# Overflow-expert path on the Pool engine: gathers issued one block earlier, marker operations split into two columns, and an added wait on the ScalarE queue before expert rows are read back

A Trainium2 kernel in raw Bass, reviewed for correctness before it was run.

## The reference

~~~python
import math, functools
import jax, jax.numpy as jnp
from jax import lax
import numpy as np
D_MODEL = 1024
BATCH = 1
SEQ = 128
DEPTH = 2
DEC_BATCH = 1
DEC_SEQ = 256
PAST_LEN = 128
GRID_W = 64
Q_BLOCK = 128
EPS = 1e-6
ROPE_THETA = 10000.0
N_EVEN = (DEPTH + 1) // 2
N_ODD = DEPTH // 2
N_MOD = 6
HY_DIM = D_MODEL // 2
HY_ORDER = 2
FILT_EMB = 33
FILT_BANDS = (FILT_EMB - 1) // 2
FILT_HIDDEN = 64
HY_MIN_DECAY = math.log(1e-2) / 1.5
HY_MAX_DECAY = math.log(1e-2) / 0.3
GQA_HEADS = 8
GQA_KV_HEADS = 2
GQA_HEAD_DIM = 64
GQA_Q = GQA_HEADS * GQA_HEAD_DIM
GQA_KV = GQA_KV_HEADS * GQA_HEAD_DIM
EVEN_IN = (HY_ORDER + 1) * HY_DIM + GQA_Q + 2 * GQA_KV
EVEN_OUT = HY_DIM + GQA_Q
MLA_HEADS = 16
MLA_NOPE_DIM = 64
MLA_ROPE_DIM = 32
MLA_QK_DIM = MLA_NOPE_DIM + MLA_ROPE_DIM
MLA_V_DIM = 64
MLA_Q_RANK = 256
MLA_KV_RANK = 128
ODD_IN = MLA_Q_RANK + MLA_KV_RANK + MLA_ROPE_DIM
ODD_OUT = MLA_HEADS * MLA_V_DIM
N_EXPERTS = 16
N_GROUPS = 4
EXPERTS_PER_GROUP = N_EXPERTS // N_GROUPS
TOP_K = 2
D_EXPERT = 256
kernel_name = 'hybrid_diffusion_hyena_gqa_mla_moe_step'
def _rmsnorm(x, g):
    xf = x.astype(jnp.float32)
    y = xf * lax.rsqrt(jnp.mean(xf * xf, axis=-1, keepdims=True) + EPS)
    return (y * g.astype(jnp.float32)).astype(x.dtype)
def _grid_positions(n):
    rows = n // GRID_W
    row = jnp.repeat(jnp.arange(rows, dtype=jnp.int32), GRID_W)
    col = jnp.tile(jnp.arange(GRID_W, dtype=jnp.int32), rows)
    return row, col
def _rope_axis(x, pos):
    npair = x.shape[-1] // 2
    freqs = ROPE_THETA ** (-jnp.arange(npair, dtype=jnp.float32) / npair)
    ang = pos.astype(jnp.float32)[:, None] * freqs[None, :]
    cos = jnp.cos(ang)[None, :, None, :]
    sin = jnp.sin(ang)[None, :, None, :]
    xf = x.astype(jnp.float32)
    x1, x2 = xf[..., :npair], xf[..., npair:]
    return jnp.concatenate([x1 * cos - x2 * sin, x2 * cos + x1 * sin], axis=-1).astype(x.dtype)
def _rope_2d(x):
    row, col = _grid_positions(x.shape[1])
    half = x.shape[-1] // 2
    return jnp.concatenate([_rope_axis(x[..., :half], row), _rope_axis(x[..., half:], col)], axis=-1)
def _rope_tail(x, n_pass):
    return jnp.concatenate([x[..., :n_pass], _rope_2d(x[..., n_pass:])], axis=-1)
def _attend(q, k, v):
    b, lq, h, dh = q.shape
    hkv = k.shape[2]
    grp = h // hkv
    nb = lq // Q_BLOCK
    qb = q.reshape(b, nb, Q_BLOCK, hkv, grp, dh).transpose(1, 0, 2, 3, 4, 5)
    kf = k.astype(jnp.float32)
    vf = v.astype(jnp.float32)
    scale = dh ** -0.5
    def one_block(qblk):
        s = jnp.einsum('bqkgd,bskd->bkgqs', qblk.astype(jnp.float32), kf) * scale
        p = jax.nn.softmax(s, axis=-1)
        return jnp.einsum('bkgqs,bskd->bqkgd', p, vf)
    o = lax.map(one_block, qb)
    o = o.transpose(1, 0, 2, 3, 4, 5).reshape(b, lq, h, v.shape[-1])
    return o.astype(q.dtype)
def _short_conv3(u, w, b):
    zero = jnp.zeros_like(u[:, :1])
    prev = jnp.concatenate([zero, u[:, :-1]], axis=1)
    nxt = jnp.concatenate([u[:, 1:], zero], axis=1)
    return w[0] * prev + w[1] * u + w[2] * nxt + b
def _hyena_spectrum(n, w1, b1, w2, b2, w3, b3, freq):
    f32 = jnp.float32
    t01 = jnp.linspace(0.0, 1.0, n, dtype=f32)
    w = (2.0 * math.pi / n) * jnp.arange(n, dtype=f32)
    bands = jnp.linspace(1e-4, FILT_BANDS - 1, FILT_BANDS, dtype=f32)
    z = jnp.concatenate([t01[:, None], jnp.cos(w[:, None] * bands[None, :]),
                         -jnp.sin(w[:, None] * bands[None, :])], axis=-1)
    fr = freq.astype(f32)
    h = jnp.sin(fr * (z @ w1.astype(f32) + b1.astype(f32)))
    h = jnp.sin(fr * (h @ w2.astype(f32) + b2.astype(f32)))
    h = (h @ w3.astype(f32) + b3.astype(f32)).reshape(n, HY_ORDER, 2, HY_DIM)
    deltas = jnp.abs(jnp.linspace(HY_MIN_DECAY, HY_MAX_DECAY, HY_DIM, dtype=f32))
    h = h * jnp.exp(-t01[:, None] * deltas[None, :])[:, None, None, :]
    h_fwd, h_bwd = h[:, :, 0], h[:, :, 1]
    filt2n = jnp.concatenate([h_fwd, jnp.zeros((1, HY_ORDER, HY_DIM), f32), h_bwd[:0:-1]], axis=0)
    filt2n = filt2n * lax.rsqrt(jnp.sum(filt2n * filt2n, axis=0, keepdims=True) + EPS)
    return jnp.fft.rfft(filt2n, axis=0)
def _hyena(u, conv_w, conv_b, spec, bias):
    n = u.shape[1]
    uc = _short_conv3(u, conv_w, conv_b)
    v, x1, x2 = jnp.split(uc, HY_ORDER + 1, axis=-1)
    def long_conv(z, spec_o, b_o):
        zf = z.astype(jnp.float32)
        y = jnp.fft.irfft(jnp.fft.rfft(zf, n=2 * n, axis=1) * spec_o[None], n=2 * n, axis=1)[:, :n]
        return y + b_o.astype(jnp.float32) * zf
    z = x1.astype(jnp.float32) * long_conv(v, spec[:, 0], bias[0])
    z = x2.astype(jnp.float32) * long_conv(z, spec[:, 1], bias[1])
    return z.astype(u.dtype)
def _moe(h, router_w, router_bias, w_gate, w_up, w_down):
    b, n, d = h.shape
    x = h.reshape(b * n, d)
    scores = jax.nn.sigmoid(jnp.dot(x.astype(jnp.float32), router_w.astype(jnp.float32)))
    sel = scores + router_bias.astype(jnp.float32)
    group_score = jnp.sum(lax.top_k(sel.reshape(-1, N_GROUPS, EXPERTS_PER_GROUP), TOP_K)[0], axis=-1)
    g_best = jnp.argmax(group_score, axis=-1)
    in_group = (jnp.arange(N_EXPERTS) // EXPERTS_PER_GROUP)[None, :] == g_best[:, None]
    _, idx = lax.top_k(jnp.where(in_group, sel, -jnp.inf), TOP_K)
    wsel = jnp.take_along_axis(scores, idx, axis=-1)
    wsel = wsel / jnp.sum(wsel, axis=-1, keepdims=True)
    gates = jnp.sum(jax.nn.one_hot(idx, N_EXPERTS, dtype=jnp.float32) * wsel[..., None], axis=1)
    a = jnp.einsum('td,edf->tef', x, w_gate)
    up = jnp.einsum('td,edf->tef', x, w_up)
    mid = jax.nn.silu(a) * up * gates[:, :, None].astype(x.dtype)
    y = jnp.einsum('tef,efd->td', mid, w_down)
    return y.reshape(b, n, d)
def setup_inputs(seed: int = 0) -> dict:
    key = jax.random.key(seed)
    ks = iter(jax.random.split(key, 64))
    def nrm(shape, scale=1.0):
        return jax.random.normal(next(ks), shape, jnp.float32) * scale
    def gain(shape):
        return 1.0 + nrm(shape, 0.02)
    return {
        'x_prompt': nrm((BATCH, SEQ, D_MODEL)),
        'x_sample': nrm((DEC_BATCH, DEC_SEQ, D_MODEL)),
        'cache_gqa_k': nrm((DEC_BATCH, N_EVEN, PAST_LEN, GQA_KV_HEADS, GQA_HEAD_DIM)),
        'cache_gqa_v': nrm((DEC_BATCH, N_EVEN, PAST_LEN, GQA_KV_HEADS, GQA_HEAD_DIM)),
        'cache_mla_ckv': nrm((DEC_BATCH, N_ODD, PAST_LEN, MLA_KV_RANK)),
        'cache_mla_krope': nrm((DEC_BATCH, N_ODD, PAST_LEN, MLA_ROPE_DIM)),
        'c': nrm((DEC_BATCH, D_MODEL)),
        'c_ctx': nrm((D_MODEL,)),
        'norm_mix': gain((DEPTH, D_MODEL)),
        'norm_ffn': gain((DEPTH, D_MODEL)),
        'w_mod': nrm((DEPTH, D_MODEL, N_MOD * D_MODEL), 0.5 * D_MODEL ** -0.5),
        'b_mod': nrm((DEPTH, N_MOD * D_MODEL), 0.02),
        'ev_w_in': nrm((N_EVEN, D_MODEL, EVEN_IN), D_MODEL ** -0.5),
        'ev_conv_w': nrm((N_EVEN, 3, (HY_ORDER + 1) * HY_DIM), 0.5),
        'ev_conv_b': nrm((N_EVEN, (HY_ORDER + 1) * HY_DIM), 0.02),
        'ev_filt_w1': nrm((N_EVEN, FILT_EMB, FILT_HIDDEN), FILT_EMB ** -0.5),
        'ev_filt_b1': nrm((N_EVEN, FILT_HIDDEN), 0.02),
        'ev_filt_w2': nrm((N_EVEN, FILT_HIDDEN, FILT_HIDDEN), FILT_HIDDEN ** -0.5),
        'ev_filt_b2': nrm((N_EVEN, FILT_HIDDEN), 0.02),
        'ev_filt_w3': nrm((N_EVEN, FILT_HIDDEN, HY_ORDER * 2 * HY_DIM), FILT_HIDDEN ** -0.5),
        'ev_filt_b3': nrm((N_EVEN, HY_ORDER * 2 * HY_DIM), 0.02),
        'ev_filt_freq': gain((N_EVEN, FILT_HIDDEN)),
        'ev_hy_bias': nrm((N_EVEN, HY_ORDER, HY_DIM), 0.5),
        'ev_q_norm': gain((N_EVEN, GQA_HEAD_DIM)),
        'ev_k_norm': gain((N_EVEN, GQA_HEAD_DIM)),
        'ev_w_out': nrm((N_EVEN, EVEN_OUT, D_MODEL), EVEN_OUT ** -0.5),
        'od_w_in': nrm((N_ODD, D_MODEL, ODD_IN), D_MODEL ** -0.5),
        'od_q_lora_norm': gain((N_ODD, MLA_Q_RANK)),
        'od_kv_lora_norm': gain((N_ODD, MLA_KV_RANK)),
        'od_w_uq': nrm((N_ODD, MLA_Q_RANK, MLA_HEADS * MLA_QK_DIM), MLA_Q_RANK ** -0.5),
        'od_w_ukv': nrm((N_ODD, MLA_KV_RANK, MLA_HEADS * (MLA_NOPE_DIM + MLA_V_DIM)), MLA_KV_RANK ** -0.5),
        'od_q_norm': gain((N_ODD, MLA_QK_DIM)),
        'od_k_norm': gain((N_ODD, MLA_QK_DIM)),
        'od_w_out': nrm((N_ODD, ODD_OUT, D_MODEL), ODD_OUT ** -0.5),
        'router_w': nrm((D_MODEL, N_EXPERTS), D_MODEL ** -0.5),
        'router_bias': nrm((N_EXPERTS,), 0.01),
        'moe_w_gate': nrm((DEPTH, N_EXPERTS, D_MODEL, D_EXPERT), D_MODEL ** -0.5),
        'moe_w_up': nrm((DEPTH, N_EXPERTS, D_MODEL, D_EXPERT), D_MODEL ** -0.5),
        'moe_w_down': nrm((DEPTH, N_EXPERTS, D_EXPERT, D_MODEL), D_EXPERT ** -0.5),
    }
def reference(x_prompt, x_sample, cache_gqa_k, cache_gqa_v, cache_mla_ckv, cache_mla_krope, c,
              c_ctx, norm_mix, norm_ffn, w_mod, b_mod,
              ev_w_in, ev_conv_w, ev_conv_b, ev_filt_w1, ev_filt_b1, ev_filt_w2, ev_filt_b2,
              ev_filt_w3, ev_filt_b3, ev_filt_freq, ev_hy_bias, ev_q_norm, ev_k_norm, ev_w_out,
              od_w_in, od_q_lora_norm, od_kv_lora_norm, od_w_uq, od_w_ukv, od_q_norm, od_k_norm, od_w_out,
              router_w, router_bias, moe_w_gate, moe_w_up, moe_w_down):
    def modulation(cond, l):
        return jax.nn.silu(cond) @ w_mod[l] + b_mod[l]
    def even_mixer(h, i, ctx_k=None, ctx_v=None):
        b, n, _ = h.shape
        u = h @ ev_w_in[i]
        s0 = (HY_ORDER + 1) * HY_DIM
        u_hy, q, k, v = jnp.split(u, [s0, s0 + GQA_Q, s0 + GQA_Q + GQA_KV], axis=-1)
        spec = _hyena_spectrum(n, ev_filt_w1[i], ev_filt_b1[i], ev_filt_w2[i], ev_filt_b2[i],
                               ev_filt_w3[i], ev_filt_b3[i], ev_filt_freq[i])
        y_hy = _hyena(u_hy, ev_conv_w[i], ev_conv_b[i], spec, ev_hy_bias[i])
        q = _rmsnorm(q.reshape(b, n, GQA_HEADS, GQA_HEAD_DIM), ev_q_norm[i])
        k = _rmsnorm(k.reshape(b, n, GQA_KV_HEADS, GQA_HEAD_DIM), ev_k_norm[i])
        v = v.reshape(b, n, GQA_KV_HEADS, GQA_HEAD_DIM)
        if ctx_k is None:
            o = _attend(q, k, v)
        else:
            q = _rope_2d(q)
            k = _rope_2d(k)
            o = _attend(q, jnp.concatenate([ctx_k, k], axis=1), jnp.concatenate([ctx_v, v], axis=1))
        y = jnp.concatenate([y_hy, o.reshape(b, n, GQA_Q)], axis=-1) @ ev_w_out[i]
        return y, (k, v)
    def mla_kv(c_kv, k_rope, i):
        b, n, _ = c_kv.shape
        kv = (c_kv @ od_w_ukv[i]).reshape(b, n, MLA_HEADS, MLA_NOPE_DIM + MLA_V_DIM)
        k_nope, v = jnp.split(kv, [MLA_NOPE_DIM], axis=-1)
        k_pe = jnp.broadcast_to(k_rope[:, :, None, :], (b, n, MLA_HEADS, MLA_ROPE_DIM))
        k = _rmsnorm(jnp.concatenate([k_nope, k_pe], axis=-1), od_k_norm[i])
        return k, v
    def odd_mixer(h, i, ctx_ckv=None, ctx_krope=None):
        b, n, _ = h.shape
        u = h @ od_w_in[i]
        c_q, c_kv, k_rope = jnp.split(u, [MLA_Q_RANK, MLA_Q_RANK + MLA_KV_RANK], axis=-1)
        c_q = _rmsnorm(c_q, od_q_lora_norm[i])
        c_kv = _rmsnorm(c_kv, od_kv_lora_norm[i])
        q = _rmsnorm((c_q @ od_w_uq[i]).reshape(b, n, MLA_HEADS, MLA_QK_DIM), od_q_norm[i])
        k, v = mla_kv(c_kv, k_rope, i)
        if ctx_ckv is not None:
            q = _rope_tail(q, MLA_NOPE_DIM)
            k = _rope_tail(k, MLA_NOPE_DIM)
            k_c, v_c = mla_kv(ctx_ckv, ctx_krope, i)
            k = jnp.concatenate([k_c, k], axis=1)
            v = jnp.concatenate([v_c, v], axis=1)
        o = _attend(q, k, v)
        return o.reshape(b, n, ODD_OUT) @ od_w_out[i], (c_kv, k_rope)
    def layer(x, l, mod, mixer):
        sh1, sc1, g1, sh2, sc2, g2 = jnp.split(mod, N_MOD, axis=-1)
        y, aux = mixer(_rmsnorm(x, norm_mix[l]) * (1.0 + sc1) + sh1)
        x = x + g1 * y
        h = _rmsnorm(x, norm_ffn[l]) * (1.0 + sc2) + sh2
        x = x + g2 * _moe(h, router_w, router_bias, moe_w_gate[l], moe_w_up[l], moe_w_down[l])
        return x, aux
    xc = x_prompt
    st_k, st_v, st_ckv, st_kr = [], [], [], []
    for l in range(DEPTH):
        i = l // 2
        mod = modulation(c_ctx, l)
        if l % 2 == 0:
            xc, (k_c, v_c) = layer(xc, l, mod, functools.partial(even_mixer, i=i))
            st_k.append(k_c)
            st_v.append(v_c)
        else:
            xc, (ckv_c, kr_c) = layer(xc, l, mod, functools.partial(odd_mixer, i=i))
            st_ckv.append(ckv_c)
            st_kr.append(kr_c)
    y_prompt = xc
    state_gqa_k = jnp.stack(st_k, axis=1)
    state_gqa_v = jnp.stack(st_v, axis=1)
    state_mla_ckv = jnp.stack(st_ckv, axis=1)
    state_mla_krope = jnp.stack(st_kr, axis=1)
    xs = x_sample
    for l in range(DEPTH):
        i = l // 2
        mod = modulation(c, l)[:, None, :]
        if l % 2 == 0:
            mixer = functools.partial(even_mixer, i=i, ctx_k=cache_gqa_k[:, i], ctx_v=cache_gqa_v[:, i])
        else:
            mixer = functools.partial(odd_mixer, i=i, ctx_ckv=cache_mla_ckv[:, i], ctx_krope=cache_mla_krope[:, i])
        xs, _ = layer(xs, l, mod, mixer)
    y_sample = xs
    return (y_prompt, y_sample, state_gqa_k, state_gqa_v, state_mla_ckv, state_mla_krope)
_drawn_inputs = setup_inputs
def setup_inputs(seed=0):
    import zlib
    import numpy as np
    out = dict(_drawn_inputs(seed))
    spreads = {}
    factors = {'cache_gqa_v': 3.049,
     'cache_mla_ckv': 2.74,
     'cache_mla_krope': 7.827,
     'ev_filt_freq': 3.438,
     'ev_q_norm': 8.0,
     'od_q_lora_norm': 8.0,
     'od_kv_lora_norm': 2.849,
     'od_q_norm': 4.945,
     'od_k_norm': 8.0}
    for name, (base, spread) in spreads.items():
        noise = np.random.default_rng([zlib.crc32(name.encode()), seed]).standard_normal(out[name].shape)
        drawn = base * np.exp(spread * noise) if base else spread * noise
        out[name] = __import__('jax').numpy.asarray(drawn.astype(out[name].dtype))
    for name, factor in factors.items():
        out[name] = (out[name] * factor).astype(out[name].dtype)
    return out
~~~

## The kernel before

This version passed the check below.

Parts that the change does not touch are left out, as marked.

~~~python
import math
from contextlib import ExitStack
import numpy as np
import concourse.bass as bass
from concourse import mybir
F32 = mybir.dt.float32
ALU = mybir.AluOpType
ACT = mybir.ActivationFunctionType
AXX = mybir.AxisListType.X
P = 128
D = 1024
KT = D // P
NPR, NSA, PAST = 128, 256, 128
T = NPR + NSA
NT = T // P
GRP = [0, 1, 1]
EPS = 1e-6
HY = D // 2
NCH = HY // P
HID, EMB = 64, 33
QH, KVH, HD = 8, 2, 64
MH, NOPE, ROPE, VD = 16, 64, 32, 64
QK = NOPE + ROPE
QR, KVR = 256, 128
ODD_IN = QR + KVR + ROPE
HG = 4
NE, DE, NG, EPG = 16, 256, 4, 4
GRID_W = 64
RING = 9
PIECE = 2048
HALF = 64
NPAIR = NE // 2
NOVER = 11
NO_ROW = 4096
NMAIN = NE * HALF
NEARLY, CYCLES = 6, 3
EXPERT_ORDER = [(e, kind) for n in range(NE + 1) for e, kind in ((n, 0), (n, 1), (n - 1, 2)) if 0 <= e < NE]
EARLY = {}
# ... lines 39 to 41 left out
OVER_SLOT = (0, 1, 4)
TWO_PI_A = 6.28125
TWO_PI_B = float(np.float32(np.round((2 * math.pi - TWO_PI_A) * 2**20) / 2**20))
TWO_PI_C = float(2 * math.pi - TWO_PI_A - TWO_PI_B)
ROUNDER = 1.5 * 2.0**23
SIN_MAX = 3.1415925
# ... lines 48 to 50 left out
CHUNKS = {
# ... lines 52 to 57 left out
MOVED = [chunk for where in CHUNKS for chunk in CHUNKS[where] if chunk[1] not in (G1, G2)]
MODA_ORDER = [(0, 0), (0, 1), (1, 0), (1, 1)]
MLA_NORM_STEPS = 7
MLA_NORM_AT = {0: 0, 1: 1, 2: 2, 3: 3, 5: 4, 6: 5, 7: 6}
MLA_AHEAD = 3
MLA_PAIRS = [(0, 0), (0, 1), (1, 0), (2, 0), (1, 1), (2, 1)]
MLA_KEYS = (3, 1, 2)
NPAIRS = NT * QH // 2
SUMS_AT, VALUES_AT, JOIN_AT = {5: 0, 9: 1, 13: 2}, {6: 0, 10: 1}, {7: 0, 11: 1}
XT_BANKS, GU_BANKS, MT_BANKS, Y_BANKS = (0, 1), (2, 3), (4, 5), (6, 7)
def shape_constants():
# ... lines 69 to 71 left out
    c["slots"] = np.tile(np.arange(P), (P, 1))
# ... lines 73 to 76 left out
    c["tables"] = np.concatenate([np.tile(np.concatenate([below, i - 3, i - 2, 2 * (e // 2), [0, HALF]]), (P, 1)),
# ... lines 78 to 142 left out
def build_step(nc, d, o):
    y_prompt, y_sample, st_k, st_v, st_ckv, st_kr = o
    NHG = MH // HG
    B = Banks()
    BANK_M = [6, 7]
# ... lines 148 to 290 left out
    with ExitStack() as ctx:
        def sb(name, *shape):
            return ctx.enter_context(nc.sbuf_tensor(name, list(shape), F32))
        def sem(name):
            return ctx.enter_context(nc.semaphore(name))
# ... lines 296 to 313 left out
        gates = sb("gates", P, NT, 2)
        pool_mark = sb("pool_mark", 1, 2)
        meta = ctx.enter_context(nc.sbuf_tensor("meta", [1, 2, 2 + NOVER], mybir.dt.int32))
        rows_in = ctx.enter_context(nc.sbuf_tensor("rows_in", [P, 2 * NPAIR], mybir.dt.int32))
        rows_over = ctx.enter_context(nc.sbuf_tensor("rows_over", [P, NOVER + 2], mybir.dt.int32))
        row_now = ctx.enter_context(nc.sbuf_tensor("row_now", [P, 1], mybir.dt.int32))
# ... lines 320 to 333 left out
        h_rows = [nc.dram_tensor(f"h_rows{l}", [T, D], F32, kind="Internal").ap() for l in range(2)]
        mod_rows = nc.dram_tensor("mod_rows", [len(MOVED), KT, 512], F32, kind="Internal").ap()
        y_rows = nc.dram_tensor("y_rows", [2 * T, D], F32, kind="Internal").ap()
# ... lines 337 to 366 left out
        H = view(0, 2, 2, NT, HY)
# ... lines 368 to 383 left out
        Y = view(13312, NT, 2, HY)
# ... lines 385 to 428 left out
        xg = [spare[:, t, :] for t in range(NT)] + [htok[:, t, :] for t in range(NT)] + [spare[:, t, :] for t in range(2)]
        xg_over = spare[:, 2, :]
        other_row = {"start": hT[:, :, :].rearrange("p a b -> p (a b)")[:, 0:512], "gqa": view(6144, 512),
                     "ffn0": view(3840, 512), "mla": view(19508, 512), "ffn1": view(3840, 512)}
# ... lines 433 to 436 left out
        ps = [ctx.enter_context(nc.psum_tensor(f"ps{b}", [P, 512], F32)) for b in range(8)]
# ... lines 438 to 470 left out
        h_stored = sem("h_stored")
        gathered = [sem(f"gathered{c}") for c in range(NPAIR)]
        early_full = [sem(f"early_full{i}") for i in range(NEARLY)]
        early_used = sem("early_used")
        over_done, over_stored = per_layer("over_done"), per_layer("over_stored")
        over_gathered, row_ready = per_layer("over_gathered"), per_layer("row_ready")
        over_full = [per_layer(f"over_full{k}") for k in "ABC"]
        over_free = per_layer("over_free")
        xt_full = [per_layer("xt_full_a"), per_layer("xt_full_d")]
        xt_read = [per_layer("xt_read_a"), per_layer("xt_read_d")]
        gu_full, silu_ready, mid_ready = per_layer("gu_full"), per_layer("silu_ready"), per_layer("mid_ready")
# ... lines 482 to 513 left out
        def rope(eng, v, tbl, ra, rb, heads, width):
# ... lines 515 to 519 left out
            for part in range(2):
                s = sin[:, :, part, :].unsqueeze(1).broadcast_to([P, heads, 2, c])
                eng.tensor_tensor(split(rb)[:, :, :, part, :], split(v)[:, :, :, 1 - part, :], s, ALU.mult)
            eng.drain()
            return eng.tensor_tensor(v, ra, rb, ALU.add)
        def mla_column(i, r):
# ... lines 526 to 536 left out
        LOADS = {"in_cond": 2, "in_x": 2, "in_mod": 2, "in_filt": 4, "in_filt2": 2, "in_filt3": 5, "in_bias": 6,  "in_mla_w": 3, "in_dft": 8, "in_attn": 6, "in_mla": 9}
# ... lines 538 to 541 left out
        def _(sp):
# ... lines 543 to 568 left out
            def send_over(l):
                nb = blocks_of(sp, l)
                with sp.Fori(0, nb) as b:
                    expert = sp.value_load(meta[0:1, l, bass.ds(b + 1, 1)], min_val=0, max_val=NE - 1)
                    for kh in range(2):
                        if kh == 0:
# ... lines 575 to 577 left out
                        for w, which in enumerate(("moe_w_gate", "moe_w_up")):
                            src = d[which][l][bass.ds(expert, 1), :, :].rearrange("e (p j) n -> p (e j) n", j=KT)[:, 4 * kh:4 * kh + 4, :]
                            dst = early_w[:, OVER_SLOT[kh], 4 * DE * w:4 * DE * (w + 1)].rearrange("p (j n) -> p j n", n=DE)
                            sp.dma_start(dst, src).then_inc(over_full[kh][l], 16)
                    sp.wait_ge(over_done[l], b + 1)
                    src = d["moe_w_down"][l][bass.ds(expert, 1), :, :].rearrange("e (j p) n -> p (e j) n", p=P)
                    sp.dma_start(early_w[:, OVER_SLOT[2], :].rearrange("p (j n) -> p j n", n=D), src).then_inc(over_full[2][l], 16)
                return nb
            def rows_back(l, nb):
                sp.wait_ge(y_stored[0][l], 16 * (NPAIR // 2))
                sp.wait_ge(y_stored[1][l], 16 * (NPAIR // 2 - 1))
                sp.wait_ge(over_stored[l], nb * 16 + 16)
                for t in range(NT):
                    sp.dma_start(y_of[1][:, t, :], y_rows[T + P * t:T + P * t + P, :]).then_inc(y_back[t], 16)
            for i, entry in enumerate(pieces):
# ... lines 593 to 595 left out
                if i == at["after0"]:
                    nb = send_over(0)
                if i == at["in1.1"] + 1:
                    rows_back(0, nb)
                    for t in range(NT):
                        sp.wait_ge(y_back[t], 32)
# ... lines 602 to 628 left out
        def _(pool):
            pool.memset(pool_mark[:, :], 0.0)
            pool.memset(condT[:, :, :], 0.0).then_inc(cond_zero, 1)
            for l in range(2):
# ... lines 633 to 643 left out
            load(pool, in_dft, bmod[:, :], d["b_mod"].rearrange("l (c n) -> (l c) n", n=512))
            load(pool, in_attn, ropeq[:, :, :, :], d["rope_q"].rearrange("p (a b c) -> p a b c", b=2, c=HD))
            load(pool, in_attn, qkgain[:, 0, :], d["ev_q_norm"][0].partition_broadcast(P))
            load(pool, in_attn, qkgain[:, 1, :], d["ev_k_norm"][0].partition_broadcast(P))
            load(pool, in_attn, ck[:, :], d["cache_gqa_k"][0, 0].rearrange("t h e -> t (h e)"))
            load(pool, in_attn, cv[:, :], d["cache_gqa_v"][0, 0].rearrange("t h e -> t (h e)"))
            load(pool, in_attn, routb[:, :], d["router_bias"].partition_broadcast(P))
            def move_row(where, i):
                l, v, half = CHUNKS[where][i]
                if v in (G1, G2):
                    return
                n = MOVED.index((l, v, half))
                pool.wait_ge(mod_out[n % 2], 16 * (n // 2 + 1))
                if n >= 2:
                    pool.wait_ge(mod_moved[n % 2], 16 * (n // 2))
                pool.dma_start(moved(where, l, v, half).rearrange("p (r j) -> p r j", j=KT),
                               mod_rows[n].rearrange("r (p j) -> p r j", j=KT)).then_inc(mod_moved[n % 2], 16)
            for i in range(len(CHUNKS["start"])):
                move_row("start", i)
            pool.wait_ge(qk_ready, 1)
            pool.dma_start(st_k[0, 0].rearrange("t h e -> t (h e)"), qkv[:, 0, QH * HD:QH * HD + KVH * HD]).then_inc(stored, 16)
            pool.dma_start(st_v[0, 0].rearrange("t h e -> t (h e)"), qkv[:, 0, QH * HD + KVH * HD:]).then_inc(stored, 16)
            pool.wait_ge(qk_ready, NT)
            for i in range(len(CHUNKS["gqa"])):
                move_row("gqa", i)
            for l in range(2):
                for t in range(NT):
                    for q in range(2):
                        drained_wait(pool, f"hN{l}.{t}", q)
                load(pool, in_route, before, d["before"])
                load(pool, in_route, slots, d["slots"])
                load(pool, in_route, ids[:, :, :], d["ids"].rearrange("p (k i) -> p k i", k=2))
                for t in range(NT):
                    for q in range(2):
                        drained_wait(pool, f"htok{l}.{t}", q)
                    pool.dma_start(h_rows[l][P * t:P * t + P, :], htok[:, t, :]).then_inc(h_stored, 16)
                pool.wait_ge(h_stored, 16 * NT * (l + 1))
                pool.drain()
                pool.wait_ge(rows_ready, l + 1)
                for c in range(NPAIR):
                    if c >= 2 * NT:
                        pool.wait_ge(xt_full[1][l], c - 2 * NT + 1)
                    pool.indirect_dma_start(xg[c], None, h_rows[l], bass.IndirectOffsetOnAxis(ap=rows_in[:, c:c + 1], axis=0), bounds_check=T - 1, oob_is_err=False).then_inc(
                        gathered[c], 16)
                def scatter(c):
                    for half in range(2):
                        pool.wait_ge(y_read[half][l], 2 * c + 2)
                    pool.indirect_dma_start(y_rows, bass.IndirectOffsetOnAxis(ap=rows_in[:, NPAIR + c:NPAIR + c + 1], axis=0), ysb[:, c % 2, :], None,
                                            bounds_check=2 * T - 1, oob_is_err=False).then_inc(over_stored[l] if c == NPAIR - 1 else y_stored[c % 2][l], 16)
                for c in range(3):
                    scatter(c)
                pool.wait_ge(over_rows[l], 1)
                pool.wait_ge(xt_full[1][l], 3)
                pool.indirect_dma_start(xg_over, None, h_rows[l], bass.IndirectOffsetOnAxis(ap=rows_over[:, 0:1], axis=0), bounds_check=T - 1, oob_is_err=False).then_inc(
                    over_gathered[l], 16)
                for c in range(3, NPAIR):
                    scatter(c)
                nb = blocks_of(pool, l)
                with pool.Fori(0, nb) as b:
                    pool.wait_ge(row_ready[l], b + 1)
                    pool.wait_ge(xt_full[1][l], b + (NPAIR + 1))
                    pool.tensor_tensor(pool_mark[:, :], pool_mark[:, :], pool_mark[:, :], ALU.mult)
                    pool.indirect_dma_start(xg_over, None, h_rows[l], bass.IndirectOffsetOnAxis(ap=row_now[:, :], axis=0), bounds_check=T - 1, oob_is_err=False).then_inc(
                        over_gathered[l], 16)
                    pool.drain()
                    pool.wait_ge(over_done[l], b + 2)
                    pool.wait_ge(y_read[1][l], b + (NE + 1))
                    pool.tensor_tensor(pool_mark[:, :], pool_mark[:, :], pool_mark[:, :], ALU.mult)
                    pool.indirect_dma_start(y_rows, bass.IndirectOffsetOnAxis(ap=to_now[0:HALF, :], axis=0), ysb[0:HALF, 0, :], None,
                                            bounds_check=2 * T - 1, oob_is_err=False).then_inc(over_stored[l], 16)
                    pool.drain()
                pool.wait_ge(over_stored[l], nb * 16 + 16)
                pool.tensor_tensor(pool_mark[:, :], pool_mark[:, :], pool_mark[:, :], ALU.mult)
                pool.drain()
                if l == 1:
                    break
                load(pool, in_mla, ckv_c, d["cache_mla_ckv"][0, 0])
                load(pool, in_mla, kr_c, d["cache_mla_krope"][0, 0])
                load(pool, in_mla, lgain[:, 0:QR], d["od_q_lora_norm"][0].partition_broadcast(P))
                load(pool, in_mla, lgain[:, QR:QR + KVR], d["od_kv_lora_norm"][0].partition_broadcast(P))
                for which, name in enumerate(("od_q_norm", "od_k_norm")):
                    load(pool, in_mla, mgain[:, which, :], d[name][0, NOPE:QK].partition_broadcast(P))
                load(pool, in_mla, head_gain[:, 0:1], d["od_q_norm"].rearrange("a n -> n a"))
                load(pool, in_mla, head_gain[0:NOPE, 2:3], d["od_k_norm"][:, 0:NOPE].rearrange("a n -> n a"))
                load(pool, in_mla, ropem, d["rope_m"].rearrange("p (a b c) -> p a b c", b=2, c=ROPE))
                pool.wait_ge(lora_ready, 1)
                pool.dma_start(st_ckv[0, 0], um[:, 0, QR:QR + KVR]).then_inc(stored, 16)
                pool.dma_start(st_kr[0, 0], um[:, 0, QR + KVR:]).then_inc(stored, 16)
                for g in range(NHG):
                    pool.wait_ge(inv_root, g + 1)
                    flat = q4.rearrange("p t h e -> p (t h) e")
                    pool.tensor_tensor(flat, flat, statA[:, 1, 0:NT * HG].unsqueeze(2).broadcast_to([P, NT * HG, QK]), ALU.mult)
                    for t in range(1, NT):
                        pool.drain()
                        rope(pool, q4[:, t, :, NOPE:QK], qtab[:, t - 1, :, :], mrb[:, 0, :, :], mrb[:, 1, :, :], HG, ROPE)
                    pool.drain().then_inc(qk_turned, 1)
                    move_row("mla", MLA_AHEAD - 1 + g)
            pool.wait_ge(stored, 16 * 4)
        @block.tensor
        def _(pe):
            def claim(stage, i=0):
                b, n = B[stage, i]
                if n:
                    pe.wait_ge(drained[b], n)
                return ps[b]
            def fill_inc(ins, stage, i=0):
                ins.then_inc(filled[B[stage, i][0]], 1)
            def weights(name, shape):
                i = at[name]
                pe.wait_ge(piece_full[i % RING], goal[i])
                return ring_view(i, shape)
            due = [0, piece_used]
            def piece_end(count=1, signal=piece_used):
                due[:] = [due[0] + count, signal]
            def product(out, lhsT, rhs, carries=True, **kw):
                mm = pe.matmul(out, lhsT, rhs, **kw)
                if due[0] and carries:
                    mm.then_inc(due[1], due[0])
                    due[:] = [0, piece_used]
                return mm
            def turn(out, src):
                mm = pe.transpose(out, src, ident[:, :])
                if due[0]:
                    mm.then_inc(due[1], due[0])
                    due[:] = [0, piece_used]
                return mm
            def mod_step(where, i):
                if i < len(CHUNKS[where]):
# ... lines 772 to 774 left out
            def mod_product(where, i):
# ... lines 776 to 787 left out
                    if v in (G1, G2):
                        mm.then_inc(piece_used, 1)
                        loaded(pe, in_dft)
                        mm = product(bank[0:2, :], chunksel[:, l * 12 + 2 * v + half, :], bmod[:, :], start=False, stop=True)
                    fill_inc(mm, name)
                    if v in (G1, G2):
# ... lines 794 to 950 left out
            def experts(l):
# ... lines 952 to 954 left out
                def turn_in(src, n):
                    for half in range(2):
                        if n is not None:
                            pe.wait_ge(xt_read[half][l], n)
                        for q in range(4):
                            mm = pe.transpose(ps[XT_BANKS[half]][:, q * P:(q + 1) * P], src[:, (4 * half + q) * P:(4 * half + q + 1) * P], ident[:, :])
                        mm.then_inc(xt_full[half][l], 1)
                def gate_up(kh, bank, xT, w):
                    for q in range(4):
# ... lines 964 to 982 left out
                def main_turn(c):
                    if c < NPAIR:
                        pe.wait_ge(gathered[c], 16 * (l + 1))
                        turn_in(xg[c], c if c else None)
                    else:
                        pe.wait_ge(over_gathered[l], 16)
                        turn_in(xg_over, c)
                def expert_weights(e, kind, shape):
                    if (e, kind) in EARLY:
# ... lines 992 to 1042 left out
                pe.wait_ge(y_read[0][l], NE - 1)
                nb = blocks_of(pe, l)
                with pe.Fori(0, nb) as b:
                    for half in range(2):
                        pe.wait_ge(xt_read[half][l], b + (NPAIR + 1))
                    pe.wait_ge(mid_ready[l], b + NE)
                    for kh in range(2):
                        pe.wait_ge(over_full[kh][l], b * 32 + 32)
                        mm = gate_up(kh, ps[GU_BANKS[0]], xgT[:, 0, :, 0:HALF], four(early_w[:, OVER_SLOT[kh], :]))
                        mm.then_inc(gu_full[l] if kh else over_free[l], 1)
                    pe.wait_ge(over_gathered[l], b * 16 + 32)
                    turn_in(xg_over, None)
                    pe.wait_ge(mt_read[l], b + NE)
                    turn_mid(0, b + (NE + 1))
# ... lines 1057 to 1062 left out
            def moe(l):
# ... lines 1064 to 1081 left out
                pe.wait_ge(plan_sums, l + 1)
                product(bank[:, 0:48], before, both, start=True, stop=False)
                product(bank[:, 16:48], onesr, both[:, 0:32], start=False, stop=False)
                product(bank[:, 32:48], onesr, both[:, 0:16], start=False, stop=True)
                for t in range(NT):
                    mm = product(bank[:, 48:64], onesr, both[:, 16 * t:16 * t + 16], start=t == 0, stop=t == NT - 1)
# ... lines 1088 to 1091 left out
                for i in range(2 * NT):
                    mm = product(bank[:, 0:2 * NPAIR], hit[:, i, :], row_table[:, 2 * NPAIR * i:2 * NPAIR * i + 2 * NPAIR], start=i == 0, stop=i == 2 * NT - 1)
                fill_inc(mm, f"idx{l}")
                mod_select(f"ffn{l}", 1)
# ... lines 1096 to 1109 left out
            def filters(od):
                for t in range(NT):
                    for r in range(2):
                        bank = claim(f"filt3.{od}", 2 * t + r)
                        mm = product(bank[:, :], hidden[:, t * P:(t + 1) * P], w3[:, 2 * od + r, :], carries=False, start=True, stop=True)
                        fill_inc(mm, f"filt3.{od}", 2 * t + r)
            def energies(od):
# ... lines 1117 to 1130 left out
            bank = claim("filt2")
            mm = product(bank[0:HID, 0:T], filtc[:, 3:3 + HID], hidden[0:HID, :], carries=False, start=True, stop=True)
            fill_inc(mm, "filt2")
            mod_step("start", 1)
# ... lines 1135 to 1181 left out
            for od in range(2):
# ... lines 1183 to 1188 left out
                for ft in range(NT):
                    for r in range(2):
                        i = 2 * ft + r
                        bank = claim(f"fwd{od}", i)
                        if ft == 0:
                            mm = product(bank[:, :], dftp[:, r, :], vtok[:, 0, :], carries=False, start=True, stop=True)
                        else:
                            for k in range(2):
# ... lines 1197 to 1326 left out
        def _(act):
# ... lines 1328 to 1421 left out
            def second_copy(i):
                nk = P if i < QH // 2 else T
                copy_out("gPT", 2 * i + 1, *turned_copy(i, 1, bank_of("gPT", 2 * i + 1)[:, 0:nk]))
            def experts(l):
                def rows_copy(dst, rows):
                    act.activation(dst, ps[XT_BANKS[0]][:, :].rearrange("p (a b) -> p a b", b=P)[:, :, 0:rows], ACT.Copy).then_inc(xt_read[0][l], 1)
                def silu(e):
                    act.activation(sil[:, e % 2, :], ps[GU_BANKS[e % 2]][:, 0:P], ACT.Silu).then_inc(silu_ready[l], 1)
                def turned(e):
                    act.activation(midT[:, e % 2, :], ps[MT_BANKS[e % 2]][:, 0:P], ACT.Copy).then_inc(mt_read[l], 1)
                def result(dst, e, done):
                    act.activation(dst, ps[Y_BANKS[e % 2]][0:HALF, :], ACT.Copy).then_inc(done[l], 1)
                def main_turned(e):
                    act.wait_ge(mt_full[l], e + 1)
                    if e >= 2:
                        act.wait_ge(y_full[l], e - 1)
                    turned(e)
                def main_result(e):
                    c, row = e // 2, HALF * (e % 2)
                    act.wait_ge(y_full[l], e + 1)
                    if c >= 2:
                        act.wait_ge(y_stored[c % 2][l], 16 * (c // 2))
                    result(ysb[row:row + HALF, c % 2, 0:512], e, y_read[0])
                act.wait_ge(xt_full[0][l], 1)
                rows_copy(xgT[:, 0, 0:4, :], P)
                for e in range(NE):
                    if e:
                        main_turned(e - 1)
                    act.wait_ge(gu_full[l], e + 1)
                    if e >= 2:
                        act.wait_ge(mid_ready[l], e - 1)
                    silu(e)
                    if e % 2 == 0:
                        c = e // 2 + 1
                        act.wait_ge(xt_full[0][l], c + 1)
                        rows_copy(xgT[:, c % 2, 0:4, :], P)
                    if e:
                        main_result(e - 1)
                main_turned(NE - 1)
                main_result(NE - 1)
                nb = blocks_of(act, l)
                with act.Fori(0, nb) as b:
                    act.wait_ge(gu_full[l], b + (NE + 1))
                    act.wait_ge(mid_ready[l], b + NE)
                    silu(0)
                    act.wait_ge(xt_full[0][l], b + (NPAIR + 2))
                    rows_copy(xgT[:, 0, 0:4, 0:HALF], HALF)
                    act.wait_ge(mt_full[l], b + (NE + 1))
                    act.wait_ge(y_full[l], b + NE)
                    turned(0)
                    act.wait_ge(y_full[l], b + (NE + 1))
                    act.wait_ge(y_stored[0][l], 16 * (NPAIR // 2))
                    act.wait_ge(over_stored[l], b * 16 + 16)
                    result(ysb[0:HALF, 0, 0:512], 0, over_done)
                act.wait_ge(y_stored[1][l], 16 * (NPAIR // 2 - 1))
                act.wait_ge(over_stored[l], nb * 16 + 16)
                for t in range(NT):
                    act.dma_start(y_of[0][:, t, :], y_rows[P * t:P * t + P, :]).then_inc(y_back[t], 16)
            def scale_first(l, t):
                act.wait_ge(y_back[t], 32 * (l + 1))
                act.activation(y_of[0][:, t, :], y_of[0][:, t, :], ACT.Copy, scale=gates[:, t, 0:1]).then_inc(y_scaled, 1)
            def next_norm(t):
                act.wait_ge(x_done, t + 1)
                norm_tile(2, t)
            def token_rows(l, t):
                for q in range(2):
                    copy_out(f"htok{l}.{t}", q, htok[:, t, q * 512:q * 512 + 512], bank_of(f"htok{l}.{t}", q)[:, :])
            def moe(l):
                act.wait_ge(moda_ready, MODA_ORDER.index((l, 1)) + 1)
                for t in range(NT):
                    act.wait_ge(x_mixed, 2 * NT * l + NT + t + 1)
                    norm_tile(2 * l + 1, t)
                    if t < 2:
                        modulate_tile(l, 1, t, f"hN{l}.{t}", 0)
                    if t == 1:
                        token_rows(l, 0)
                modulate_tile(l, 1, 2, f"hN{l}.2", 0)
                mod_row(f"ffn{l}", 0)
                token_rows(l, 1)
                copy_out(f"router{l}", 0, scores, bank_of(f"router{l}")[:, 0:NT * NE], func=ACT.Sigmoid)
                token_rows(l, 2)
                mod_row(f"ffn{l}", 1)
                for i in range(2):
                    mod_gate(f"ffn{l}", i)
                experts(l)
            for i in range(2):
                act.wait_ge(sin_arg, i + 1)
                act.activation(hidden[0:HID, :], hidden[0:HID, :], ACT.Sin).then_inc(sin_done, 1)
                mod_step("start", i)
            def filter_squares(od, t):
                act.wait_ge(sum_ready, od * NT + t + 1)
                if od:
                    filled_wait(act, "energy0", min(t, 1))
                act.activation(filt[:, t, 0, :], sqd, ACT.Copy)
                act.activation(sqs[:, t, 0, :], sqd, ACT.Square)
                act.activation(sqs[:, t, 1, :], filt[:, t, 1, :], ACT.Square)
                act.drain().then_inc(esq_ready, 1)
            def energy_roots(od):
                for g in range(2):
                    act.wait_ge(eroot, 2 * od + g + 1)
                    act.activation(esc[:, g, :], esc[:, g, :], ACT.Sqrt).then_inc(escale_ready, 1)
            def heads_copy(q):
                for t in range(NT):
                    copy_out(f"qkv{q}", t, qkv[:, t, q * 256:(q + 1) * 256], bank_of(f"qkv{q}", t)[:, 0:256])
            for t in range(NT):
                filter_squares(0, t)
                if t:
                    mod_step("start", t + 1)
            loaded(act, in_x)
            for t in range(NT):
                norm_tile(0, t)
# ... lines 1533 to 1583 left out
            for t in range(NT):
                copy_out("um", t, um[:, t, :], bank_of("um", t)[:, 0:ODD_IN])
                act.drain()
                act.activation(junk[:, t, 0:QR], um[:, t, 0:QR], ACT.Square, accum_out=statA[:, 0, t:t + 1])
                ins = act.activation(junk[:, t, QR:QR + KVR], um[:, t, QR:QR + KVR], ACT.Square, accum_out=statA[:, 0, NT + t:NT + t + 1])
# ... lines 1589 to 1621 left out
        def _(dve):
            def settle():
                dve.drain()
            def bank_of(stage, i=0):
                return ps[B[stage, i][0]]
            def mod_step(where, i):
# ... lines 1628 to 1642 left out
                A = modA[:, l, which, :, :]
# ... lines 1644 to 1738 left out
            def mla_norm(g, step):
# ... lines 1740 to 1766 left out
                else:
                    shape = [P, NT + 1, HG, ROPE]
                    dve.tensor_tensor(k4[:, :, :, NOPE:QK], kp.unsqueeze(2).broadcast_to(shape), by_key(1).unsqueeze(3).broadcast_to(shape), ALU.mult)
                    dve.drain().then_inc(qk_ready, 1)
            def mla_tables():
                key_rope = um[:, :, QR + KVR:ODD_IN]
# ... lines 1773 to 1853 left out
            def plan_rows(l):
                bank = filled_wait(dve, f"rank{l}")
                ranks = by(bank[:, 0:48], NE)
                each = lambda table: table.unsqueeze(1).broadcast_to([P, NT, NE])
                dve.tensor_tensor(by(place_block[:, 0:48], 2), by(bank[:, 0:48], 2), row_base.unsqueeze(1).broadcast_to([P, NT * NPAIR, 2]), ALU.add)
                dve.scalar_tensor_tensor(out=by(place_block[:, 48:96], NE), in0=ranks, scalar=float(HALF), in1=each(pair_base), op0=ALU.is_ge, op1=ALU.add)
                settle()
# ... lines 1861 to 1868 left out
                tabs = pair_ids.rearrange("p (m t c) -> p m t c", m=2, t=NT)
                dve.tensor_tensor(tabs, pair_base[:, 0::2].unsqueeze(1).unsqueeze(1).broadcast_to([P, 2, NT, NPAIR]), block.unsqueeze(3).broadcast_to([P, 2, NT, NPAIR]), ALU.is_equal)
                dve.wait_ge(in_route, 48 * (l + 1))
                dve.tensor_tensor(hit.rearrange("p (m t) c -> p m t c", m=2), slots.unsqueeze(1).unsqueeze(1).broadcast_to([P, 2, NT, P]),
                                  place.unsqueeze(3).broadcast_to([P, 2, NT, P]), ALU.is_equal)
                settle()
                dve.tensor_tensor(row_table[:, 0:4 * NT * NPAIR].rearrange("p (i k c) -> p k i c", k=2, c=NPAIR), by(pair_ids, NPAIR).unsqueeze(1).broadcast_to([P, 2, 2 * NT, NPAIR]),
                                  ids[:, :, :].unsqueeze(3).broadcast_to([P, 2, 2 * NT, NPAIR]), ALU.mult)
                dve.drain().then_inc(hit_ready, 1)
                bank = filled_wait(dve, f"idx{l}")
                drain_inc(dve.tensor_scalar(rows_in[:, :], bank[:, 0:2 * NPAIR], float(NO_ROW), None, ALU.add), f"idx{l}")
                dve.drain().then_inc(rows_ready, 1)
            ranks, size = plan[:, 1080:1128], plan[:, 1128:1144]
            ends = [plan[:, 1144:1168], plan[:, 1168:1192]]
# ... lines 1883 to 1946 left out
            def plan_over(l):
# ... lines 1948 to 1953 left out
                dve.tensor_tensor(row_table[:, 0:4 * NT * NOVER].rearrange("p (i k c) -> p k i c", k=2, c=NOVER), tabs.unsqueeze(1).broadcast_to([P, 2, n, NOVER]),
                                  ids[:, :, :].unsqueeze(3).broadcast_to([P, 2, n, NOVER]), ALU.mult)
                dve.drain().then_inc(over_hit[l], 1)
            def over_lists(l):
                dve.wait_ge(over_idx[l], 1)
                dve.tensor_scalar(rows_over[0:HALF, 0:NOVER], ps[MT_BANKS[0]][0:HALF, 256:256 + NOVER], float(NO_ROW), None, ALU.add)
                dve.tensor_scalar(rows_to[0:HALF, :], ps[MT_BANKS[0]][0:HALF, 256 + NOVER:256 + 2 * NOVER], float(NO_ROW), None, ALU.add)
                dve.drain().then_inc(over_rows[l], 1)
                dve.tensor_copy(row_now[:, :], rows_over[:, 1:2]).then_inc(row_ready[l], 1)
            def experts(l):
                def rows_copy(dst, rows):
# ... lines 1965 to 1969 left out
                def main_result(e):
# ... lines 1971 to 1974 left out
                    result(ysb[row:row + HALF, c % 2, 512:], e)
                dve.wait_ge(xt_full[1][l], 1)
                rows_copy(xgT[:, 0, 4:8, :], P)
                for e in range(NE):
# ... lines 1979 to 1982 left out
                    if e % 2 == 0:
                        c = e // 2 + 1
                        dve.wait_ge(xt_full[1][l], c + 1)
                        rows_copy(xgT[:, c % 2, 4:8, :], P)
                    if e:
# ... lines 1988 to 2000 left out
                main_result(NE - 1)
                nb = blocks_of(dve, l)
                with dve.Fori(0, nb) as b:
                    dve.wait_ge(silu_ready[l], b + (NE + 1))
                    dve.wait_ge(mt_full[l], b + NE)
                    middle(0)
                    dve.wait_ge(xt_full[1][l], b + (NPAIR + 2))
                    rows_copy(xgT[:, 0, 4:8, 0:HALF], HALF)
                    dve.tensor_copy(row_now[:, :], rows_over[:, bass.ds(b + 2, 1)]).then_inc(row_ready[l], 1)
                    dve.wait_ge(y_full[l], b + (NE + 1))
                    dve.wait_ge(y_stored[0][l], 16 * (NPAIR // 2))
                    dve.wait_ge(over_stored[l], b * 16 + 16)
                    dve.tensor_copy(to_now[0:HALF, :], rows_to[0:HALF, bass.ds(b, 1)])
                    settle()
                    result(ysb[0:HALF, 0, 512:], 0)
# ... lines 2016 to 2045 left out
            dve.memset(onesm, 1.0)
            dve.drain().then_inc(ones_set, 1)
            hid = hidden[0:HID, :]
            loaded(dve, in_filt)
# ... lines 2050 to 2080 left out
            def energies(od):
                for g in range(2):
                    bank = filled_wait(dve, f"energy{od}", g)
                    drain_inc(dve.tensor_scalar(esc[:, g, :], bank[:, :], 0.5, EPS, ALU.mult, ALU.add), f"energy{od}", g)
                    dve.drain().then_inc(eroot, 1)
            def spectrum(od):
                for g in range(2):
# ... lines 2088 to 2096 left out
                for ft in range(NT):
                    dve.tensor_tensor(H[:, od, 0, ft, :], H[:, od, 0, ft, :], hybias[:, od, :], ALU.add)
                dve.drain().then_inc(spec_done, 6)
            filters(0)
            norm(0)
# ... lines 2102 to 2108 left out
            drain_inc(dve.tensor_copy(convT[:, :, :], bank[:, 0:48].rearrange("p (a b) -> p a b", b=3 * NCH)), "convT")
            dve.drain().then_inc(conv_copied, 1)
            filters(1)
            energies(1)
# ... lines 2113 to 2116 left out
            QKH = QH + KVH
# ... lines 2118 to 2232 left out
_OUTS = [(1, NPR, D), (1, NSA, D), (1, 1, NPR, KVH, HD), (1, 1, NPR, KVH, HD), (1, 1, NPR, KVR), (1, 1, NPR, ROPE)]
def kernel(**inputs):
    import concourse.bacc as _bacc
    from concourse.bass_utils import run_bass_kernel_spmd as _run
    nc = _bacc.Bacc("TRN2", target_bir_lowering=False, num_devices=1)
    arrays, dram = {}, {}
    for name, a in list(inputs.items()) + list(shape_constants().items()):
        a = np.ascontiguousarray(a)
        arrays[f"in_{name}_dram"] = a
        dram[name] = nc.dram_tensor(f"in_{name}_dram", a.shape, mybir.dt.from_np(a.dtype), kind="ExternalInput").ap()
    outs = [nc.dram_tensor(f"out_{i}_dram", shape, F32, kind="ExternalOutput").ap() for i, shape in enumerate(_OUTS)]
# ... lines 2244 to 2247 left out
~~~

## The change

The overflow loop of the mixture-of-experts layer used to start the gather of block b+1 inside trip b. The new version issues the gather of block 1 before the last main scatter, so that trip b fetches block b+2 as soon as PE has transposed block b+1 and the rows are waiting when the next trip needs them. The marker operations on `pool_mark` use separate columns, which makes one drain per trip unnecessary. Since the last gather now has no PE consumer, ScalarE waits for it before it reloads rows from `y_rows`.

~~~diff
--- before.py
+++ after.py
@@ -695,26 +695,30 @@
                 pool.wait_ge(over_rows[l], 1)
                 pool.wait_ge(xt_full[1][l], 3)
                 pool.indirect_dma_start(xg_over, None, h_rows[l], bass.IndirectOffsetOnAxis(ap=rows_over[:, 0:1], axis=0), bounds_check=T - 1, oob_is_err=False).then_inc(
                     over_gathered[l], 16)
-                for c in range(3, NPAIR):
+                for c in range(3, NPAIR - 1):
                     scatter(c)
+                pool.wait_ge(row_ready[l], 1)
+                pool.wait_ge(xt_full[1][l], NPAIR + 1)
+                pool.indirect_dma_start(xg_over, None, h_rows[l], bass.IndirectOffsetOnAxis(ap=row_now[:, :], axis=0), bounds_check=T - 1, oob_is_err=False).then_inc(
+                    over_gathered[l], 16)
+                scatter(NPAIR - 1)
                 nb = blocks_of(pool, l)
                 with pool.Fori(0, nb) as b:
-                    pool.wait_ge(row_ready[l], b + 1)
-                    pool.wait_ge(xt_full[1][l], b + (NPAIR + 1))
-                    pool.tensor_tensor(pool_mark[:, :], pool_mark[:, :], pool_mark[:, :], ALU.mult)
+                    pool.wait_ge(row_ready[l], b + 2)
+                    pool.wait_ge(xt_full[1][l], b + (NPAIR + 2))
+                    pool.tensor_tensor(pool_mark[:, 0:1], pool_mark[:, 0:1], pool_mark[:, 0:1], ALU.mult)
                     pool.indirect_dma_start(xg_over, None, h_rows[l], bass.IndirectOffsetOnAxis(ap=row_now[:, :], axis=0), bounds_check=T - 1, oob_is_err=False).then_inc(
                         over_gathered[l], 16)
                     pool.drain()
                     pool.wait_ge(over_done[l], b + 2)
                     pool.wait_ge(y_read[1][l], b + (NE + 1))
-                    pool.tensor_tensor(pool_mark[:, :], pool_mark[:, :], pool_mark[:, :], ALU.mult)
+                    pool.tensor_tensor(pool_mark[:, 1:2], pool_mark[:, 1:2], pool_mark[:, 1:2], ALU.mult)
                     pool.indirect_dma_start(y_rows, bass.IndirectOffsetOnAxis(ap=to_now[0:HALF, :], axis=0), ysb[0:HALF, 0, :], None,
                                             bounds_check=2 * T - 1, oob_is_err=False).then_inc(over_stored[l], 16)
-                    pool.drain()
                 pool.wait_ge(over_stored[l], nb * 16 + 16)
-                pool.tensor_tensor(pool_mark[:, :], pool_mark[:, :], pool_mark[:, :], ALU.mult)
+                pool.tensor_tensor(pool_mark[:, 0:1], pool_mark[:, 0:1], pool_mark[:, 0:1], ALU.mult)
                 pool.drain()
                 if l == 1:
                     break
                 load(pool, in_mla, ckv_c, d["cache_mla_ckv"][0, 0])
@@ -1473,8 +1477,9 @@
                     act.wait_ge(y_stored[0][l], 16 * (NPAIR // 2))
                     act.wait_ge(over_stored[l], b * 16 + 16)
                     result(ysb[0:HALF, 0, 0:512], 0, over_done)
                 act.wait_ge(y_stored[1][l], 16 * (NPAIR // 2 - 1))
+                act.wait_ge(over_gathered[l], nb * 16 + 32)
                 act.wait_ge(over_stored[l], nb * 16 + 16)
                 for t in range(NT):
                     act.dma_start(y_of[0][:, t, :], y_rows[P * t:P * t + P, :]).then_inc(y_back[t], 16)
             def scale_first(l, t):
~~~

## The check

The check is the build for the chip, then a run in the instruction-level simulator with its race detector on. The run must end, and the outputs must be finite and agree with the reference within bounds. The ways it can end:

A. it passes
B. a data race: two accesses to the same memory (SBUF, PSUM or DRAM) that nothing orders, a PSUM bank conflict among them
C. a semaphore race: a wait that different increments can meet, or an increment or clear that is not ordered with a wait and can change what the wait sees
D. deadlock or hang: instructions wait on each other for ever, whether the build finds the cycle, the simulator stops, or the run times out
E. NaN or inf turns up in an output or on the way
F. wrong values: finite, but they differ from the reference by more than the check allows
G. a read of memory that was never written or still holds another tile's data, or an access out of bounds
H. the build refuses the kernel: no space, an operand or instruction that the hardware rules do not allow, or a check of the builder such as low-precision accumulation
I. the chip stops the program with an error

## The review, before the run

NPAIR is 8, NE is 16 and NOVER is 11; nb is the number of overflow blocks in a layer.

**xg_over and over_gathered.** The first gather brings the count to 16. PE's `main_turn(8)` waits for 16 and raises `xt_full[1]` to 9. The new gather before the loop waits `xt_full[1][l], NPAIR + 1` = 9, so block 0 has been transposed before it is overwritten. It brings the count to 32.

PE trip b waits `b * 16 + 32`, then raises `xt_full[1]` to b+10. Pool trip b waits `b + (NPAIR + 2)` = b+10, gathers block b+2 and brings the count to 48+16b. That is the value PE trip b+1 waits for. Each gather starts only after PE has passed the wait for the one before it. No two gathers can therefore share a partial count.

**row_now.** DVE writes column 1 with `row_ready` = 1, and the early gather waits for 1. DVE trip b writes column b+2 after `xt_full[1]` reaches b+10. PE grants that only once `over_gathered` is at least 16b+32, so the previous gather has finished reading `row_now`. The write raises `row_ready` to b+2, which is Pool's new wait. Data order is right: PE trip 0 transposes block 1, and trip 1 transposes block 2.

**Extra blocks.** The last trip copies column nb+1, which is at most 12 of the 13 in `rows_over`. A list without a token sums to 0 + `NO_ROW` = 4096. That is above `T - 1`, so the row is skipped with `oob_is_err=False`. Columns 11 and 12 matter only for nb ≥ 10. DVE already copied the same columns before the change.

**Deadlock.** The early gather now precedes `scatter(7)`. `scatter(6)` needs `y_read` = 14, and ScalarE reaches `main_result(13)` only after waiting for `xt_full[0]` = 9. The shown DVE order implies the same for half 1. `row_ready` = 1 follows `over_rows`, which Pool has already passed. `main_result(15)` waits for scatters 1, 3 and 5, not 7. Inside the loop, PE's transposition for trip b does not wait for scatter b. No cycle found.

**over_stored and over_done.** The order is unchanged. ScalarE waits `b * 16 + 16` before raising `over_done`, so scatter b starts after the earlier ones have landed.

**pool_mark.** Column 0 is touched at the top of a trip, and the remaining drain follows it. Column 1 is touched after that drain, and the next trip's drain separates it from its next use. The operation after the loop uses column 0, already drained. The drain after that operation covers column 1 before layer 1. The removed drain did not protect `to_now` or `ysb`, whose reuse is held by `over_stored`.

**The unconsumed last gather.** The total is 16(nb+2) = `nb * 16 + 32`, exactly the added ScalarE wait. It orders the `y_of[0]` loads after the gather. Through `y_back` it orders DVE's next-layer write of `row_now` and any later reuse that follows `y_back`. `h_rows` is separate for each layer.

**Least trust.** Two paths have no wait of their own on `over_gathered`: `rows_back` on SP, writing `y_of[1]`, and Pool's `in_mla` loads, whose targets include views. "DMA: Bandwidth & Descriptors" in the Trainium skill says that a shared queue does not order two DMAs' completion, so an overlap of either with `spare[:, 2, :]` would need something else to order it.

The definition of `y_of` is not shown. Two buffers of shape [P, NT, D] fit `spare` and `htok`, and a wait placed only on ScalarE fits `y_of[0]` being `spare`. Pool's loads may run beside the `y_of` loads in both versions, so in that layout they cannot overlap `spare`. This closes the suspicion by inference, not by a quoted line.

**Numerics, shapes and build.** The same arithmetic runs on the same blocks. The `[1, 1]` slices are legal, and the register expression has a form already in use.

Chances: A 75%, B 16%, C 2%, D 3%, E 0.5%, F 1%, G 1.5%, H 0.5%, I 0.5%.

Forecast: A

## The result

The version passed the check. It also gave the right result on a Trainium2 chip.

## An earlier try

An earlier version of this change failed with a data race:

~~~text
RaceCondition: Single-core race (core 0)
READ(pool_mark) without proper synchronization with prior op WRITE(pool_mark) which is Pool instruction #66, but this READ is only synchronized with Pool instructions through #46.
Prior Instruction I-761 :  PL TensorTensor wait:S[xt_full_d0]>=R[Pool_tmp_758] out=[dt.float32@pool_mark_set:[[2, 1], [1, 2]]] in=[dt.float32@pool_mark_set:[[2, 1], [1, 2]], dt.float32@pool_mark_set:[[2, 1], [1, 2]]] op=AluOpType.mult 
Current Instruction I-769 :  PL TensorTensor wait:S[y_read_d0]>=R[Pool_tmp_766] out=[dt.float32@pool_mark_set:[[2, 1], [1, 2]]] in=[dt.float32@pool_mark_set:[[2, 1], [1, 2]], dt.float32@pool_mark_set:[[2, 1], [1, 2]]] op=AluOpType.mult 
~~~

From that version to this one:

~~~diff
--- before.py
+++ after.py
@@ -701,28 +701,29 @@
                 pool.wait_ge(row_ready[l], 1)
                 pool.wait_ge(xt_full[1][l], NPAIR + 1)
                 pool.indirect_dma_start(xg_over, None, h_rows[l], bass.IndirectOffsetOnAxis(ap=row_now[:, :], axis=0), bounds_check=T - 1, oob_is_err=False).then_inc(
                     over_gathered[l], 16)
                 scatter(NPAIR - 1)
                 nb = blocks_of(pool, l)
                 with pool.Fori(0, nb) as b:
                     pool.wait_ge(row_ready[l], b + 2)
                     pool.wait_ge(xt_full[1][l], b + (NPAIR + 2))
-                    pool.tensor_tensor(pool_mark[:, :], pool_mark[:, :], pool_mark[:, :], ALU.mult)
+                    pool.tensor_tensor(pool_mark[:, 0:1], pool_mark[:, 0:1], pool_mark[:, 0:1], ALU.mult)
                     pool.indirect_dma_start(xg_over, None, h_rows[l], bass.IndirectOffsetOnAxis(ap=row_now[:, :], axis=0), bounds_check=T - 1, oob_is_err=False).then_inc(
                         over_gathered[l], 16)
+                    pool.drain()
                     pool.wait_ge(over_done[l], b + 2)
                     pool.wait_ge(y_read[1][l], b + (NE + 1))
-                    pool.tensor_tensor(pool_mark[:, :], pool_mark[:, :], pool_mark[:, :], ALU.mult)
+                    pool.tensor_tensor(pool_mark[:, 1:2], pool_mark[:, 1:2], pool_mark[:, 1:2], ALU.mult)
                     pool.indirect_dma_start(y_rows, bass.IndirectOffsetOnAxis(ap=to_now[0:HALF, :], axis=0), ysb[0:HALF, 0, :], None,
                                             bounds_check=2 * T - 1, oob_is_err=False).then_inc(over_stored[l], 16)
                 pool.wait_ge(over_stored[l], nb * 16 + 16)
-                pool.tensor_tensor(pool_mark[:, :], pool_mark[:, :], pool_mark[:, :], ALU.mult)
+                pool.tensor_tensor(pool_mark[:, 0:1], pool_mark[:, 0:1], pool_mark[:, 0:1], ALU.mult)
                 pool.drain()
                 if l == 1:
                     break
                 load(pool, in_mla, ckv_c, d["cache_mla_ckv"][0, 0])
                 load(pool, in_mla, kr_c, d["cache_mla_krope"][0, 0])
                 load(pool, in_mla, lgain[:, 0:QR], d["od_q_lora_norm"][0].partition_broadcast(P))
                 load(pool, in_mla, lgain[:, QR:QR + KVR], d["od_kv_lora_norm"][0].partition_broadcast(P))
                 for which, name in enumerate(("od_q_norm", "od_k_norm")):
                     load(pool, in_mla, mgain[:, which, :], d[name][0, NOPE:QK].partition_broadcast(P))
@@ -2011,19 +2012,18 @@
                     dve.wait_ge(xt_full[1][l], b + (NPAIR + 2))
                     rows_copy(xgT[:, 0, 4:8, 0:HALF], HALF)
                     dve.tensor_copy(row_now[:, :], rows_over[:, bass.ds(b + 2, 1)]).then_inc(row_ready[l], 1)
                     dve.wait_ge(y_full[l], b + (NE + 1))
                     dve.wait_ge(y_stored[0][l], 16 * (NPAIR // 2))
                     dve.wait_ge(over_stored[l], b * 16 + 16)
                     dve.tensor_copy(to_now[0:HALF, :], rows_to[0:HALF, bass.ds(b, 1)])
                     settle()
                     result(ysb[0:HALF, 0, 512:], 0)
-                dve.wait_ge(over_gathered[l], nb * 16 + 32)
                 for h2 in range(2):
                     for c in range(2):
                         drained_wait(dve, f"modsel{l}.{G2}.{h2}", c)
             def join(l, t, part):
                 ya, yb = y_of[0][:, t, :], y_of[1][:, t, :]
                 settle()
                 if part == 0:
                     dve.wait_ge(y_back[t], 32 * (l + 1))
                     dve.wait_ge(y_scaled, NT * l + t + 1)
~~~

## Which parts matter

Each of these was run through the same check:

- the change without its part at lines 699 to 705 (from `for c in range(3, NPAIR):`) of the kernel before: failed with a data race ("RaceCondition: Single-core race (core 0) / READ(pool_mark) without proper synchronization with prior op WRITE(pool_mark) which is Pool instruction #67, but this READ is only synchronized with Pool instructions through #66. / Prior Instruction I-767 :  PL TensorTensor wait:S[y_read_d0]>=R[Pool_tmp_764] out=[dt.float32@pool_mark_set+1:[[2, 1], [1, 1]]] in=[dt.float32@pool_mark_set+1:[[2, 1], [1, 1]], dt.float32@pool_mark_set+1:[[2, 1], [1, 1]]] op=AluOpType.mult ")
- the change without its part at lines 711 to 716 (from `pool.tensor_tensor(pool_mark[:, :], pool_mark[:, :], pool_mark[:, :], `) of the kernel before: passed the check
- the change without its part at lines 1477 to 1477 (from `act.wait_ge(over_stored[l], nb * 16 + 16)`) of the kernel before: passed the check

## Why

The result is a pass. Two of the risky places were tested by further runs, and the others rest on counting.

**pool_mark.** The earlier try had no drain inside the trip and used the full width, `pool_mark[:, :]`, for both marks. The detector named I-769, the mark whose wait is on `y_read_d0`. It read what I-761, the mark that waits on `xt_full_d0`, had written, and it was ordered only through Pool instruction #46. Program order on Pool alone therefore did not satisfy the detector.

This version orders the marks by two means:
- The top mark uses `pool_mark[:, 0:1]`, and the remaining `pool.drain()` follows it.
- The second mark uses `pool_mark[:, 1:2]`. The next access to column 1 comes after the next trip's drain.

The mark after the loop uses column 0 again, and the last trip's drain has already covered it. The drain after `pool.wait_ge(h_stored, 16 * NT * (l + 1))` stands between the memset and the first mark.

The run without lines 699 to 705 brings back the full-width top mark while the trailing drain stays removed. It failed with a race on the write at `pool_mark_set+1`, the column 1 mark. By the code, its next overlapping reader is a later trip's top mark. The narrow top mark, or some other ordering in place of the drain, is therefore needed once the trailing drain goes.

The run without lines 711 to 716 restores the trailing drain and the wide marks there, and it passes. Narrowing the top mark alone is compatible with the old layout.

The run without lines 699 to 705 says nothing about the early gather. By count it would also have stalled: it raises `over_gathered` only to `nb * 16 + 16`, while ScalarE waits for `nb * 16 + 32`. The race was reported first.

**xg_over.** `xt_full[1]` is raised after the second half of a transposition. The early gather waits for `NPAIR + 1` = 9, the count PE reaches after block 0. Trip b waits for `b + (NPAIR + 2)`, reached after block b+1. Pool's new `row_ready` wait already implies this one, since DVE raises `row_ready` to b+2 only after `xt_full[1]` reaches b+10. Had the loop kept both old counts, trip 0 could have gathered into `xg_over` before PE read block 1 (not run).

**row_now.** DVE writes column b+2 after `xt_full[1]` reaches b+10. PE raises that only after `pe.wait_ge(over_gathered[l], b * 16 + 32)`, so the previous gather has finished reading its indices. Pool then waits `row_ready` at b+2. The old `b + 1` would have let trip 0 gather with column 1 again (not run).

**Progress.** The early gather stands before `scatter(NPAIR - 1)` and waits for 9 transpositions. The `scatter(6)` before it already needs `y_read` at 14, and ScalarE gives result 13 only after `xt_full[0]` reaches 9. Results 14 and 15 wait for scatters 1, 3 and 5, not for scatter 7.

**The last gather.** It fetches column nb+1, which no PE trip consumes. The ScalarE wait matches the full count, 16(nb + 2), so it can be met. The run without it passed, so the check does not need it. Why is not settled. `y_of` may not overlap `xg_over`. The rows may all be skipped, since an empty entry becomes 4096, above `T - 1`. Or the detector may accept the issue order. Compared with the earlier try, this version also dropped DVE's wait on the same count.

## On a chip

This version also gave the right result on a Trainium2 chip, but nothing printed says how many overflow blocks that run used. If later code reuses the bytes of the last gather without a wait or a drain that covers it, the shared queue does not supply the order: "DMA: Bandwidth & Descriptors" in the Trainium skill says that a shared queue does not order the completion of two DMAs. "GPSIMD Engine Reference" there warns about Pool instructions that read what a different core wrote; `pool_mark` has one partition, so that warning does not reach the undrained marks, and nothing printed tells what they would do on silicon.

## The review in hindsight

The forecast was right. The `pool_mark` paragraph did the deciding work: it followed each column through the remaining drain into the next trip, and the earlier try and the run without lines 699 to 705 both failed on exactly this memory. The counts for `over_gathered`, `xt_full[1]` and `row_ready` are consistent with the pass.

One step is weaker than it sounds. The review says that "a wait placed only on ScalarE fits `y_of[0]` being `spare`" and closes the suspicion about `rows_back` with it. It marked this as inference. The run without the ScalarE wait passed, so the check does not confirm that overlap; it does not rule it out either. The review's own "Extra blocks" paragraph says that a list without a token is skipped, which would leave the last gather with nothing to write if every entry of column nb+1 is empty.

## What to carry to other kernels

When a drain is removed from a loop body, list every pair of accesses it ordered, across the back edge too, and find for each pair what still orders it, or, for one engine's operands in SBUF that start at the same partition as here, show that their bytes are disjoint. A marker operation of one or two elements counts: here the detector twice reported an unordered read after a Pool write of `pool_mark`. When a gather moves one block earlier, work out again every wait threshold around it, since some move and some stay, and recompute the final total that later waits expect. A wait that was added is not proof that an overlap exists; the same version without it passed here, which does not show that the wait can be dropped on a chip.
